# A change to a kernel

A Trainium2 kernel in raw Bass. Each change is traced through the code before it is run; then its result is given, and at the end why.

## The inputs

From the reference program:

~~~python
D_MODEL = 1024
BATCH = 1
SEQ = 512
DEPTH = 4
DEC_BATCH = 8
DEC_SEQ = 1
PAST_LEN = 256
PAGE_SIZE = 128
N_MIXERS = 3
POOL_WINDOWS = (2, 4, 8, 16)
N_POOL_GROUPS = len(POOL_WINDOWS)
POOL_GROUP = D_MODEL // N_POOL_GROUPS
POOL_HIST = max(POOL_WINDOWS) - 1
CONV_WIDTH = 31
CONV_HIST = CONV_WIDTH - 1
N_HEADS = 8
HEAD_DIM = D_MODEL // N_HEADS
QK_DIM = HEAD_DIM // 2
D_FF = -(-8 * D_MODEL // (3 * 256)) * 256
QBLOCK = 128
NORM_EPS = 1e-6
MASK_VALUE = -1e30
N_POOL_LAYERS = len(range(0, DEPTH, N_MIXERS))
N_CONV_LAYERS = len(range(1, DEPTH, N_MIXERS))
N_ATTN_LAYERS = len(range(2, DEPTH, N_MIXERS))
kernel_name = "pool_conv_diffattn_hybrid_step"
~~~

The reference program's inputs, by name, type and shape:

~~~text
x_prompt: float32 [1, 512, 1024]
x_sample: float32 [8, 1, 1024]
state_pool: float32 [2, 8, 15, 1024]
state_conv: float32 [1, 8, 30, 1024]
cache_k: float32 [1, 20, 128, 8, 2, 64]
cache_v: float32 [1, 20, 128, 8, 128]
page_table: int32 [8, 2]
norm_mix: float32 [4, 1024]
norm_ffn: float32 [4, 1024]
pool_w: float32 [2, 4, 256, 256]
pool_scale: float32 [2, 1024]
conv_w_in: float32 [1, 1024, 2048]
conv_b_in: float32 [1, 2048]
conv_dw: float32 [1, 31, 1024]
conv_dw_b: float32 [1, 1024]
conv_ln_g: float32 [1, 1024]
conv_ln_b: float32 [1, 1024]
conv_w_out: float32 [1, 1024, 1024]
conv_b_out: float32 [1, 1024]
attn_w_qkv: float32 [1, 1024, 3072]
attn_q_norm: float32 [1, 64]
attn_k_norm: float32 [1, 64]
attn_lq1: float32 [1, 64]
attn_lk1: float32 [1, 64]
attn_lq2: float32 [1, 64]
attn_lk2: float32 [1, 64]
attn_subln: float32 [1, 128]
attn_w_o: float32 [1, 1024, 1024]
ffn_w_gate: float32 [4, 1024, 2816]
ffn_w_up: float32 [4, 1024, 2816]
ffn_w_down: float32 [4, 2816, 1024]
~~~

## The kernel

This version passes the check below. Parts that the changes do not touch are left out, as marked.

~~~python
import math
from contextlib import ExitStack
import numpy as np
import concourse.bass as bass
from concourse import mybir
F32 = mybir.dt.float32
F32R = mybir.dt.float32r
I32 = mybir.dt.int32
ALU = mybir.AluOpType
ACT = mybir.ActivationFunctionType
AX = mybir.AxisListType
P = 128
D = 1024
KT = D // P
SEQ, DEC = 512, 8
T = SEQ + DEC
HALF = T // 2
# ... lines 18 to 22 left out
HIST_P, HIST_C, TAPS = 15, 30, 31
# ... lines 24 to 100 left out
DVE_TILES, POOL_TILES, PE_TILES = (1, 3), (0, 2), (4, 5, 6, 7)
SHIFTS, ROUNDS = 4, 8
ZW = SEQ + SHIFTS * (ROUNDS - 1)
TAPS_IN_LOOP = (0, 4, 10, 17, 23, 30, 46, 62)
PRODUCTS_IN_LOOP = (4, 12, 20, 28, 36, 44, 56, 62)
BY_SP = 8
# ... lines 107 to 135 left out
def trunk_step(nc, x_prompt, x_sample, state_pool, state_conv, cache_k, cache_v, page_table,
# ... lines 137 to 143 left out
    with ctx:
# ... lines 145 to 165 left out
        sq = fixed("sq", [P, 2, T])
# ... lines 167 to 171 left out
        avg = fixed("avg", [P, P])
# ... lines 173 to 254 left out
        conv = take("conv", [P, KT, T])
# ... lines 256 to 270 left out
        def shift(j, f):
            s, c = divmod(f, 4)
            n = ZW if s < SHIFTS - 1 else ZW - SHIFTS
            return glu_z[j % 2][32 * s:32 * s + 32, c, 0:n], glu[32 * c:32 * c + 32, PE_TILES[j], s:s + n]
# ... lines 275 to 330 left out
        acc = nc.alloc_psum_tensor("acc", [P, 4, 512], F32)
# ... lines 332 to 335 left out
        def sem(name):
            return ctx.enter_context(nc.semaphore(name))
# ... lines 338 to 355 left out
        ready0 = sem("ready0")
        stored, moved, last_stored = sem("stored"), sem("moved"), sem("last_stored")
        act_seq, dve_seq, pool_seq = sem("act_seq"), sem("dve_seq"), sem("pool_seq")
        mix_hi_ok, mix_lo_ok = sem("mix_hi_ok"), sem("mix_lo_ok")
        glu_ready, gate_ready = sem("glu_ready"), sem("gate_ready")
        conv_dve_ready, conv_pe_ready, conv_s_ready = sem("conv_dve_ready"), sem("conv_pe_ready"), sem("conv_s_ready")
# ... lines 362 to 368 stand in the diff
        nsq_ready, nrm_ready, nrm_ln, nrm_exp = sem("nsq_ready"), sem("nrm_ready"), sem("nrm_ln"), sem("nrm_exp")
        qkn_ready, t_ready, t_taken = sem("qkn_ready"), sem("t_ready"), sem("t_taken")
        qk_ready, s_taken, max_ready, exp_done, a_ready, at_ready, at_taken, pv_done = (
            sem(n) for n in ("qk_ready", "s_taken", "max_ready", "exp_done", "a_ready", "at_ready", "at_taken", "pv_done"))
# ... lines 373 to 390 left out
        XS = ((xn0, xn0_hi, xn0_lo, slice(0, 4)), (xn0, xn0_hi, xn0_lo, slice(4, 8)), (xt, xt_hi, xt_lo, 1),
# ... lines 392 to 400 left out
        def block_bank(J, b):
            return (pair[:, J % 2, 0:HALF], bank6[:, 0:HALF], None, acc[:, 2, 0:HALF], None, acc[:, 3, 0:HALF], None)[b if b % 2 else 0]
# ... lines 403 to 410 left out
        def smp_bank(q):
            return acc[:, 1, :] if q else bank7[:]
        def halves(t):
            return t.rearrange("p (h c) -> p h c", h=2)
        def sample_taps(k):
            return vec[:, V_DW:V_DW + TAPS * KT].rearrange("p (w k) -> p k w", k=KT)[:, k].unsqueeze(2)\
                .to_broadcast([P, KT // 2, DEC, TAPS])
        def sample_bias(k):
            return vec[:, V_DWB + k.start:V_DWB + k.stop].unsqueeze(2).to_broadcast([P, KT // 2, DEC])
        TP = {"start": 0, "conv": 12, "pool1": 18, "end": 34}
        @block.sync
        def _(sp):
            def into_raw(slot, src, cols):
                sp.dma_start(raw[:, slot, 0:cols].rearrange("p (k c) -> p k c", c=src.shape[-1]), src).then_inc(landed[slot], 16)
            def load(n, src, cols=1024):
                if n.start >= 4:
                    sp.wait_ge(split_lo, n.start - 3)
                into_raw(raw_of(n).slot(4), src, cols)
# ... lines 429 to 433 left out
            def load_ffn(layer):
                base = UNIT[f"ffn{layer}"]
                base_load = raw_of(At(base)).start
                def gate_up(g, f):
                    return tiles((ffn_w_gate, ffn_w_up)[g][layer], 0, KT, slice(f * P, (f + 1) * P))
                def down_tile(half, d):
                    k0, k1 = ((0, 6), (6, FH))[d % 2]
                    return tiles(ffn_w_down[layer], FH * half + k0, FH * half + k1, slice(d // 2 * P, (d // 2 + 1) * P))
# ... lines 442 to 462 left out
            for rows in (slice(0, DEC), slice(96, P)):
# ... lines 464 to 468 left out
            load_ffn(0)
            def shifted(j):
                i = PE_TILES[j]
# ... lines 472 to 478 stand in the diff
            for i in range(KT):
                for half in range(2):
                    table[i][half] = sp.value_load(page_table[i:i + 1, half:half + 1], min_val=0, max_val=cache_k.shape[1] - 1)
                    load(At(UNIT["conv_in"] + 2 * i + half), tiles(conv_w_in[0], 0, KT, slice(half * D + i * P, half * D + (i + 1) * P)))
# ... lines 483 to 488 left out
                    for s in range(SHIFTS):
                        for c in range(4):
                            sp.dma_start(taps_z[32 * s:32 * s + 32, c], taps_t[32 * c:32 * c + 32, s]).then_inc(taps_in, 16)
# ... lines 492 to 499 stand in the diff
                    sp.dma_start(dst[:, j, :], cache[0, bass.ds(table[b][j], 1)].rearrange("o p h d -> p (o h d)")).then_inc(landed_sem, 16)
            ck = cache_k.rearrange("l n p h c d -> l n p h (c d)")
            for h in range(HEADS):
                for j in range(3):
                    load(At(UNIT["qkv"] + 3 * h + j), tiles(attn_w_qkv[0], 0, KT, slice(j * D + h * P, j * D + (h + 1) * P)))
# ... lines 505 to 509 left out
            for i in range(4):
                load(At(UNIT["w_o"] + i), tiles(attn_w_o[0], 0, KT, slice(i * P, (i + 1) * P)))
# ... lines 512 to 528 left out
            for i in range(4, KT):
                load(At(UNIT["w_o"] + i), tiles(attn_w_o[0], 0, KT, slice(i * P, (i + 1) * P)))
# ... lines 531 to 546 left out
        def _(pe):
            def half_products(m, h, w_tile, s, k_hi, k_lo, start, stop):
                b = 2 * m.slot(2) + h
                for t, (w, v) in enumerate(((w_hi[s], k_hi), (w_hi[s], k_lo), (w_lo[s], k_hi))):
                    last = pe.matmul(acc[:, b, 0:HALF], w[:, w_tile * P:(w_tile + 1) * P],
                                     v[:, h * HALF:(h + 1) * HALF],
# ... lines 553 to 558 left out
            def unit(n, m, hi, lo, k0=0, k1=KT, kn_=KT, before=None):
                pe.wait_ge(split_lo, (n + 1).v)
                if k0 == 0 and (m.i is not None or m.start >= 2):
                    pe.wait_ge(evacuated, (m + -1).v)
                for k in range(k0, k1):
                    if before is not None:
# ... lines 565 to 567 left out
            def means(r):
                pe.wait_ge(sq_added, 8 * r)
                pe.wait_ge(rstd_ready, r)
                for h in range(2):
                    last = pe.matmul(pair[:, h, 0:HALF], avg[:], sqacc[:, h * HALF:(h + 1) * HALF], start=True, stop=True)
# ... lines 573 to 581 left out
            def batch(b, parts, dst=None):
                if b >= 2:
                    pe.wait_ge(tp_taken, b - 1)
                to = bank[b % 2]
# ... lines 586 to 589 left out
            def token_means():
# ... lines 591 to 594 left out
                pe.matmul(pair[0:DEC, 1, 8:10], sqacc[:, SEQ:T], avg[:, 0:2], start=True, stop=True).then_inc(mean_ready, 1)
# ... lines 596 to 602 left out
            def pool(q):
                u, m0, mix = UNIT[f"pool{q}"], TILE[f"pool{q}"], MIX[f"pool{q}"]
                x_tok = POOL_IN[q][0]
                def bands(m):
# ... lines 607 to 612 left out
                    cols = slice(m * P, (m + 1) * P)
# ... lines 614 to 620 left out
                def samples():
                    pe.matmul(smp_bank(q)[:, 0:DEC], avg[0:DEC, :], smp_diag[:], start=True, stop=True).then_inc(smp_full, 1)
# ... lines 623 to 692 left out
            def start_tile(n, k, to, taken):
                if taken:
                    pe.wait_ge(tp_taken, taken)
                for b in range(4):
                    pe.wait_ge(rows_in[b], 16)
                    last = pe.transpose(to[:, b * P:(b + 1) * P], x_rows[:, b, k * P:(k + 1) * P], ident)
# ... lines 699 to 705 left out
            def ffn(layer):
# ... lines 707 to 710 left out
                def block(J, b):
# ... lines 712 to 715 left out
                    for k in range(4):
                        cols = slice(k * P, (k + 1) * P)
                        for t, (w, v) in enumerate(((hi, x_hi), (hi, x_lo), (lo, x_hi))):
                            last = pe.matmul(block_bank(J, b), w[:, cols], v[:, k, :], start=k + t == 0 and b in (0, 1, 3, 5),
# ... lines 720 to 762 left out
            def turn_tile(layer, m0, m):
# ... lines 764 to 766 left out
                for b in range(4):
                    last = pe.transpose(bank6[:, b * P:(b + 1) * P], src[:, b * P:(b + 1) * P], ident)
                last.then_inc(tp_full, 1)
                pe.wait_ge(tp_taken, tb)
# ... lines 771 to 779 stand in the diff
                        last = pe.matmul(to[32 * c:32 * c + 32, :], diag_z[j % 3][0:rows, r, c, :],
                                         glu_z[j % 2][0:rows, c, SHIFTS * r:SHIFTS * r + SEQ], start=r == 0, stop=r == ROUNDS - 1)
                last.then_inc(tile_stacked, 1)
            def conv_mixer():
                u, m0 = UNIT["conv_in"], TILE["conv_in"]
                for i in range(KT):
                    for half in range(2):
# ... lines 787 to 791 left out
                        if n == 12:
                            pe.wait_ge(tp_taken, TP["conv"] + 4)
# ... lines 794 to 796 left out
                    if i in (1, 2):
                        pe.wait_ge(hist_in, 48)
                        for b in range(2 * i - 2, 2 * i):
                            batch(TP["conv"] + b, [(240 * k + 120 * t, chist_rows[:, t, (2 * b + k) * P:(2 * b + k + 1) * P])
                                                   for k in range(2) for t in range(2)])
                pe.wait_ge(conv_dve_ready, 1)
                stacked(2, pair[:, 0, :])
                pe.wait_ge(glu_ready, KT)
# ... lines 805 to 836 stand in the diff
                    for h in range(2):
                        last = pe.matmul(pair[:, h, 0:HALF], avg[:], glu[:, k, h * HALF:(h + 1) * HALF],
                                         start=k == 0, stop=k == KT - 1)
                last.then_inc(cvar, 1)
# ... lines 841 to 844 left out
                for k in range(KT + 2):
                    for i, t in ((0, k), (1, k - 2)):
                        if 0 <= t < KT:
                            if i == 0:
                                pe.wait_ge(mix_hi_ok, MIX["conv"] + t + 1)
                                for w in (w_hi, w_lo):
                                    for h in range(2):
                                        pe.matmul(acc[:, h, 0:HALF], w[0][:, t * P:(t + 1) * P], mix_hi[:, t, h * HALF:(h + 1) * HALF],
                                                  start=t == 0 and w is w_hi, stop=False)
                                pe.wait_ge(mix_lo_ok, MIX["conv"] + t + 1)
                                for h in range(2):
                                    last = pe.matmul(acc[:, h, 0:HALF], w_hi[0][:, t * P:(t + 1) * P],
                                                     mix_lo[:, t, h * HALF:(h + 1) * HALF], start=False, stop=t == KT - 1)
# ... lines 858 to 863 left out
            def attention():
                u, m0 = UNIT["qkv"], TILE["qkv"]
                pe.wait_ge(consts_in, 16)
                def stats(i):
# ... lines 868 to 875 left out
                    for t in range(2):
                        last = pe.matmul(pair[:, t, 0:HALF], blk, sq[:, 0, t * HALF:(t + 1) * HALF], start=True, stop=True)
# ... lines 878 to 959 left out
                pe.wait_ge(tp_taken, TP["conv"] + 6)
# ... lines 961 to 975 left out
                for h in range(HEADS + 2):
                    def mid():
# ... lines 978 to 989 left out
                    def mid():
# ... lines 991 to 1005 left out
                    def mid():
# ... lines 1007 to 1089 left out
        def _(act):
# ... lines 1091 to 1095 left out
            def split(n, cols=1024):
                q = raw_of(n)
                act.wait_ge(landed[q.slot(4)], (q.turn(4).v + 1) * 16)
                if n.start >= 2:
                    act.wait_ge(units_done, (n + -1).v)
                act.activation(w_hi[n.slot(2)][:, 0:cols], raw[:, q.slot(4), 0:cols], ACT.Copy).then_inc(split_hi, 1)
            def squares(r, m, c):
                if r > 1 or m.start >= 2:
                    act.wait_ge(sq_added, m.v + (8 * r - 9))
                act.activation(sq[:, c % 2, :], tile_of(x, m), ACT.Square).then_inc(sq_ready, 1)
# ... lines 1106 to 1200 left out
            def ffn(layer):
# ... lines 1202 to 1228 left out
                def copy_begun(J, b):
# ... lines 1230 to 1234 left out
                    act.activation(begun[b // 2][:], pair[:, J % 2, 0:HALF], ACT.Copy).then_inc(begun_ok, 1)
# ... lines 1236 to 1265 left out
                def join(j, ahead, last):
                    J, f = PAIRS * layer + j, PLAIN + j
                    for b in range(7):
                        if b == 6:
# ... lines 1270 to 1272 left out
                            act.activation(silu2[:, HALF:T], silu2[:, HALF:T], ACT.Silu).then_inc(sg_ready, 1)
# ... lines 1274 to 1290 left out
                def down_first():
                    for c in range(KT):
                        n = At(u + DOWN[0] + 2 * c)
                        if c + 1 < KT:
                            split(n + 2, 768)
                            split(n + 3, 640)
# ... lines 1297 to 1306 left out
                def down(i):
                    for c in range(4):
                        n, m = at(u + DOWN[1] + 2 * c, 8, i), at(c, 4, i)
                        last = i != 0 and c == 3 if layer >= 2 else False
                        if n.i is not None or n.start + 2 < UNITS:
                            split(n + 2, 1024 if layer < 2 and c == 3 or last else 768)
# ... lines 1313 to 1316 left out
                        if n.i is not None or n.start + 3 < UNITS:
                            split(n + 3, 1024 if layer < 2 and c == 3 or last else 640)
                        if layer < 2 or layer == 2 and m.start < KT - 1:
                            updated(r + 1, m0 + DOWN_M[1], m, c, gain)
                for half in range(2):
                    for j in PAIRS_OF[half]:
                        last = j == PAIRS_OF[half][-1]
                        def ahead(b):
                            if not last:
                                high(j + 1, b)
                            elif b in (4, 6):
                                split(At(u + DOWN[half] + b // 2 - 2), (768, 640)[b // 2 - 2])
# ... lines 1329 to 1341 left out
            def take_turned(layer, m):
                tb = TP["pool1" if layer == 2 else "end"] + 2 * m
                cols = slice(m * P, (m + 1) * P)
                if layer == 2:
                    take_batch(tb, x_turned[:, :, cols], bank6[:, :].rearrange("p (b c) -> p b c", b=4))
                    take_batch(tb + 1, xs_l[:, cols], bank7[0:DEC, 0:P])
# ... lines 1348 to 1350 left out
            def conv_mixer():
# ... lines 1352 to 1355 left out
                def products(f0, f1):
                    for f in range(f0, min(f1, TAPS * len(POOL_TILES))):
                        t, w = divmod(f, TAPS)
                        i = POOL_TILES[t]
                        if w == 0:
                            act.wait_ge(glu_ready, i + 1)
                            act.activation(conv[:, i, 0:SEQ], glu[:, i, 0:SEQ], ACT.Identity, scale=tap(0, i),
                                           bias=vec[:, V_DWB + i:V_DWB + i + 1]).then_inc(prod_ready, 1)
                        else:
                            p = (TAPS - 1) * t + w - 1
                            if p >= 3:
                                act.wait_ge(prod_added, p - 2)
                            act.activation(prod_p[:, p % 3, :], glu[:, i, w:w + SEQ], ACT.Copy, scale=tap(w, i)).then_inc(prod_ready, 1)
                def take_sum(j, summed):
                    k = PE_TILES[j]
# ... lines 1371 to 1382 stand in the diff
                        take_sum(1, bank7)
                    act.wait_ge(evacuated, m0 + 2 * i + 2)
                    if i >= 2:
                        act.wait_ge(glu_ready, i - 1)
                    act.activation(gate_s[:, i % 2, :], act_in[:, 1, :], ACT.Sigmoid,
                                   bias=vec[:, V_BIN + KT + i:V_BIN + KT + i + 1]).then_inc(gate_ready, 1)
                    if i in (1, 2):
# ... lines 1390 to 1401 stand in the diff
                take_sum(2, pair[:, 0, :])
                take_sum(3, acc[:, 2, :])
                for k in range(KT):
                    act.wait_ge(cent, k + 1)
                    act.activation(glu[:, k, 0:T], conv[:, k, :], ACT.Square).then_inc(csq, 1)
                act.wait_ge(cvar, 1)
                step(act.activation(halves(lnb[:]), pair[:, :, 0:HALF], ACT.Ln, bias=eps[:]))
                act.activation(sq[:, 0, :], lnb[:], ACT.Exp, scale=-0.5).then_inc(crstd, 1)
                for k in range(KT):
                    act.wait_ge(cnorm, k + 1)
                    act.activation(conv[:, k, :], glu[:, k, 0:T], ACT.Silu, scale=vec[:, V_LNG + k:V_LNG + k + 1],
                                   bias=vec[:, V_LNB + k:V_LNB + k + 1]).then_inc(cact, 1)
                    act.wait_ge(cact, k + 1)
                    act.activation(mix_hi[:, k, :], conv[:, k, :], ACT.Copy).then_inc(mix_hi_ok, 1)
                for i in range(KT):
                    split(At(UNIT["conv_out"] + i + 2))
                    updated(3, TILE["conv_out"], At(i), i, V_FFN + 8)
            def attention():
                u, m0 = UNIT["qkv"], TILE["qkv"]
                token_scale(4)
                def norm(i, dst):
                    act.wait_ge(nrm_ready, i + 1)
                    act.activation(halves(dst[:]), pair[:, :, 0:HALF], ACT.Ln, bias=eps[:]).then_inc(nrm_ln, 1)
                    act.wait_ge(nrm_ln, i + 1)
                    act.activation(dst[:], dst[:], ACT.Exp, scale=-0.5).then_inc(nrm_exp, 1)
                def square(i, src, m):
# ... lines 1428 to 1430 left out
                    act.activation(sq[:, 0, :], src[:], ACT.Square).then_inc(nsq_ready, 1)
# ... lines 1432 to 1445 left out
                def take_keys(i):
                    for n in range(3 * i, min(3 * i + 2, KEY_BANKS)):
                        act.wait_ge(keys_turned, n + 1)
                        b, p = divmod(n, 4)
                        act.activation(k_place[b][:, :, 2 * p * P:2 * (p + 1) * P], acc[:, n % 4, :].rearrange("p (j c) -> p j c", j=2),
                                       ACT.Copy).then_inc(keys_act, 1)
                def take_head(h):
# ... lines 1453 to 1455 left out
                    act.activation(mix_hi[:, h, 0:SEQ], acc[:, TURN_BANK[h], :], ACT.Copy, scale=sub_gain[:]).then_inc(mix_hi_ok, 1)
                for h in range(HEADS + 2):
                    n = At(u + 3 * h)
                    g = h - 1
                    if h < HEADS:
                        split(n + 2)
                    if 1 <= h <= HEADS:
# ... lines 1463 to 1465 left out
                        for j, to in enumerate((k_tok, v_tok)):
                            act.activation(to[:, g % 2], pair[:, j, :].rearrange("p (b c) -> p b c", b=4), ACT.Copy).then_inc(t_taken, 1)
# ... lines 1468 to 1558 left out
        def _(dve):
# ... lines 1560 to 1564 left out
            def split(n, cols=1024):
                dve.wait_ge(split_hi, (n + 1).v)
                if n.start >= 2:
                    dve.wait_ge(units_done, (n + -1).v)
                dve.tensor_tensor(w_lo[n.slot(2)][:, 0:cols], raw[:, raw_of(n).slot(4), 0:cols],
                                  w_hi[n.slot(2)][:, 0:cols].bitcast(F32), ALU.subtract).then_inc(split_lo, 1)
# ... lines 1571 to 1578 left out
            def pool(q):
# ... lines 1580 to 1586 left out
                def update(m):
# ... lines 1588 to 1594 left out
                    dve.scalar_tensor_tensor(halves(x[:, m, :]), accumulator(At(m0 + m)), vec[:, s:s + 1], halves(x[:, m, :]),
                                             ALU.mult, ALU.add).then_inc(evacuated, 1)
# ... lines 1597 to 1608 left out
                if q == 0:
                    for b in range(2, 4):
                        dve.wait_ge(rows_in[b], 16)
                        dve.tensor_tensor_reduce(out=ss_junk[:, b, :], in0=x_rows[:, b, :], in1=x_rows[:, b, :], scale=1.0, scalar=0.0,
                                                 op0=ALU.mult, op1=ALU.add, accum_out=tok[:, SS + b:SS + b + 1]).then_inc(ss_ready, 1)
# ... lines 1614 to 1684 left out
            def ffn(layer):
# ... lines 1686 to 1691 left out
                def scaled(k):
                    g = vec[:, V_FFN + 8 * layer + k:V_FFN + 8 * layer + k + 1]
                    for h, to in enumerate((xn0, xn1)):
                        cols = slice(h * HALF, (h + 1) * HALF)
# ... lines 1696 to 1703 left out
                def w_sum_2(j):
# ... lines 1705 to 1710 left out
                    dve.tensor_tensor(w_sum[:, 0, :], up[:, 0:512], up[:, 512:1024], ALU.add).then_inc(w_summed, 1)
# ... lines 1712 to 1727 left out
                for c in range(PLAIN):
# ... lines 1729 to 1747 left out
                    if c == 1:
                        dve.wait_ge(x_scaled, layer + 1)
                        dve.wait_ge(stored, 16 * STORED[("pool0", "conv", "attn", "pool1")[layer]])
                        for to, a, b, made in ((xt[:, 0], xn1[:, 0:4], xn0[:, 0:4], 0), (xt[:, 1], xn1[:, 4:8], xt[:, 0], 1),
# ... lines 1752 to 1754 left out
                            dve.tensor_tensor(to, a, b, ALU.subtract).then_inc(x_summed, 1)
# ... lines 1756 to 1779 left out
                def join(j, ahead, last):
                    J, f = PAIRS * layer + j, PLAIN + j
                    gate_0, only_t1, gate_1 = (block_bank(J, b) for b in (1, 3, 5))
                    for b in range(7):
                        dve.wait_ge(blk_done, 7 * J + b + 1)
                        if b == 1:
                            dve.wait_ge(begun_ok, 3 * J + 1)
                            dve.wait_ge(h_ready, FT * layer + f)
                            dve.tensor_tensor(silu2[:, 0:HALF], gate_0, begun[0][:], ALU.add).then_inc(joined, 1)
                        if b == 3:
                            dve.wait_ge(begun_ok, 3 * J + 2)
                            dve.tensor_tensor(with_t1[:], only_t1, begun[1][:], ALU.add).then_inc(joined, 1)
                        if b == 4:
                            dve.wait_ge(begun_ok, 3 * J + 3)
                            dve.tensor_tensor(up_1, only_t1, begun[2][:], ALU.add).then_inc(joined, 1)
                        if b == 5:
                            dve.wait_ge(joined, 4 * J + 2)
                            dve.tensor_tensor(silu2[:, HALF:T], gate_1, with_t1[:], ALU.add).then_inc(joined, 1)
                        if b == 6:
# ... lines 1799 to 1801 left out
                            dve.tensor_tensor(h2[:, 0:HALF], block_bank(J, 6), silu2[:, 0:HALF], ALU.mult).then_inc(h_ready, 1)
# ... lines 1803 to 1812 left out
                def down_first():
                    for c in range(KT):
# ... lines 1815 to 1824 left out
                        dve.tensor_tensor(halves(x[:, c, :]), accumulator(At(c)), halves(x[:, c, :]), ALU.add).then_inc(evacuated, 1)
                        if c + 1 < KT:
                            split(n + 3, 640)
# ... lines 1828 to 1831 left out
                def down(i):
                    for c in range(4):
                        n, m = at(u + DOWN[1] + 2 * c, 8, i), at(c, 4, i)
                        last = i != 0 and c == 3 if layer >= 2 else False
                        if n.i is not None or n.start + 2 < UNITS:
                            split(n + 2, 1024 if layer < 2 and c == 3 or last else 768)
                        dve.wait_ge(units_done, (n + 2).v)
                        out = tile_of(x, m) if layer < 3 else x_out[:, c, :]
                        dve.tensor_tensor(halves(out), accumulator(At(c)), halves(tile_of(x, m)), ALU.add)\
                           .then_inc(evacuated, 1)
                        if n.i is not None or n.start + 3 < UNITS:
                            if layer == 2 and n.i is None and m.start == KT - 1:
                                dve.wait_ge(sq_ready, 48)
                                dve.wait_ge(sq_added, 47)
                                dve.tensor_tensor(sqacc[:], sqacc[:], sq[:, 1, :], ALU.add).then_inc(sq_added, 1)
                            split(n + 3, 1024 if layer < 2 and c == 3 or last else 640)
                        if gain is not None:
                            next_low(XIN[r + 1], m, gain)
                for half in range(2):
                    for j in PAIRS_OF[half]:
                        last = j == PAIRS_OF[half][-1]
                        def ahead(b):
                            if not last:
                                low(j + 1, b)
                            elif b in (4, 6):
                                split(At(u + DOWN[half] + b // 2 - 2), (768, 640)[b // 2 - 2])
# ... lines 1858 to 1868 left out
            def conv_mixer():
# ... lines 1870 to 1874 left out
                step(dve.tensor_copy(by_shift[:, 0:ROUNDS - 1], vec[:, V_DW:V_DW + n].rearrange(
                    "p (r s i) -> p r s i", r=ROUNDS - 1, s=SHIFTS)[:, :, :, PE_TILES[0]:KT]))
                step(dve.memset(by_shift[:, ROUNDS - 1], 0.0))
                dve.tensor_copy(by_shift[:, ROUNDS - 1, 0:SHIFTS - 1], vec[:, V_DW + n:V_DW + TAPS * KT].rearrange(
                    "p (s i) -> p s i", s=SHIFTS - 1)[:, :, PE_TILES[0]:KT]).then_inc(taps_ready, 1)
                def taps(f0, f1):
                    for f in range(f0, f1):
                        t, w = divmod(f, TAPS)
                        i = DVE_TILES[t]
                        tap = vec[:, V_DW + w * KT + i:V_DW + w * KT + i + 1]
                        tap_sum = pair[:, t % 2, :]
                        out = conv[:, i, 0:SEQ] if w == TAPS - 1 else tap_sum
                        if w == 0:
                            ins = dve.tensor_scalar(out, glu[:, i, 0:SEQ], tap, vec[:, V_DWB + i:V_DWB + i + 1], ALU.mult, ALU.add)
                        else:
                            ins = dve.scalar_tensor_tensor(out, glu[:, i, w:w + SEQ], tap, tap_sum, ALU.mult, ALU.add)
                        if w < TAPS - 1:
                            step(ins)
                        else:
                            ins.then_inc(conv_dve_ready, 1)
                for i in range(KT):
                    n = At(u + 2 * i)
                    dve.wait_ge(units_done, (n + 1).v)
                    if i:
# ... lines 1899 to 1909 stand in the diff
                                             gate_s[:, i % 2, :], ALU.add, ALU.mult).then_inc(glu_ready, 1)
# ... lines 1911 to 1922 stand in the diff
                step(dve.tensor_copy(hist_c[:, k, :, HIST_C], glu[:, k, HIST_C + SEQ:HIST_C + T]))
                step(dve.tensor_tensor(prod_s[:], hist_c[:, k], sample_taps(k), ALU.mult))
                step(dve.tensor_reduce(conv[:, k, SEQ:T], prod_s[:], AX.X, ALU.add))
                dve.tensor_tensor(conv[:, k, SEQ:T], conv[:, k, SEQ:T], sample_bias(k), ALU.add).then_inc(conv_s_ready, 1)
                k = slice(0, 4)
# ... lines 1928 to 1937 stand in the diff
                dve.wait_ge(crstd, 1)
                for j in range(KT + 2):
                    if j < KT:
                        dve.tensor_tensor(glu[:, j, 0:T], conv[:, j, :], sq[:, 0, :], ALU.mult).then_inc(cnorm, 1)
                    if j >= 2:
                        k = j - 2
                        dve.wait_ge(mix_hi_ok, MIX["conv"] + k + 1)
                        dve.tensor_tensor(mix_lo[:, k, :], conv[:, k, :], mix_hi[:, k, :].bitcast(F32), ALU.subtract).then_inc(mix_lo_ok, 1)
                u = UNIT["conv_out"]
                for i in range(KT):
                    dve.wait_ge(units_done, u + i + 1)
                    dve.scalar_tensor_tensor(halves(x[:, i, :]), accumulator(At(i)), vec[:, V_BOUT + i:V_BOUT + i + 1],
                                             halves(x[:, i, :]), ALU.add, ALU.add).then_inc(evacuated, 1)
                    split(At(u + i + 2))
                    next_low(XIN[3], At(i), V_FFN + 8)
            def attention():
                u, m0 = UNIT["qkv"], TILE["qkv"]
                dve.wait_ge(rstd_ready, 5)
                def project(h, j, dst):
# ... lines 1957 to 1965 left out
                    split(n + 2)
                def maxima(g, piece):
# ... lines 1968 to 1971 left out
                    for off, i in PIECES[piece]:
                        for c in range(2):
                            w, j = (i + 1) * P, i % 2
                            last = dve.tensor_tensor_reduce(
                                out=s_buf[:, c, off:off + w], in0=pair[:, c, off:off + w], in1=bias_h[:, g % 2, SEQ - w:SEQ],
                                scale=1.0, scalar=-3e38, op0=ALU.add, op1=ALU.max, accum_out=row_scl[:, c, j:j + 1])
# ... lines 1978 to 1980 left out
                def weights(g, piece):
# ... lines 1982 to 1991 left out
                    for off, i in PIECES[piece]:
                        w, j = (i + 1) * P, i % 2
                        dve.wait_ge(dve_seq, seq[0])
                        last = dve.scalar_tensor_tensor(a_buf[:, off:off + w], s_buf[:, 0, off:off + w], row_inv[:, 0, j:j + 1],
                                                        t_buf[:, off:off + w], ALU.mult, ALU.add)
                    last.then_inc(a_ready, 1)
                def take_output(g):
# ... lines 1999 to 2006 left out
                    dve.tensor_reduce(o_ss[:, :, g], o_sq[:].rearrange("p (b c) -> p b c", b=4), AX.X, ALU.add)\
# ... lines 2008 to 2129 left out
                for i in range(KT):
                    dve.wait_ge(units_done, u + i + 1)
                    dve.tensor_tensor(halves(x[:, i, :]), accumulator(At(i)), halves(x[:, i, :]), ALU.add).then_inc(evacuated, 1)
# ... lines 2133 to 2143 left out
        def _(pool_e):
            def add_squares(r):
                for m in range(KT - (r == 6)):
                    pool_e.wait_ge(sq_ready, 8 * r + m - 7)
                    if m == 0:
                        if r > 1:
                            pool_e.wait_ge(mean_ready, r - 1)
                        pool_e.tensor_copy(sqacc[:], sq[:, 0, :]).then_inc(sq_added, 1)
                    else:
                        pool_e.wait_ge(sq_added, 8 * r + m - 8)
                        pool_e.tensor_tensor(sqacc[:], sqacc[:], sq[:, m % 2, :], ALU.add).then_inc(sq_added, 1)
# ... lines 2155 to 2173 left out
            pool_e.memset(avg[:], 1.0 / D).then_inc(ready0, 1)
# ... lines 2175 to 2197 left out
            for q in range(2):
# ... lines 2199 to 2211 left out
                for t, i in enumerate(POOL_TILES):
                    out = conv[:, i, 0:SEQ]
                    for w in range(1, TAPS):
                        p = (TAPS - 1) * t + w - 1
                        if t == 1 and w in DIAGONALS_AT:
# ... lines 2217 to 2219 left out
                            if j == 3:
                                pool_e.wait_ge(tile_stacked, 1)
                            diagonals(j)
                        pool_e.wait_ge(prod_ready, TAPS * t + w + 1)
                        if w > 1:
                            pool_e.wait_ge(prod_added, p)
                        pool_e.tensor_tensor(out, out, prod_p[:, p % 3, :], ALU.add).then_inc(prod_added, 1)
                k = slice(0, 4)
                pool_e.wait_ge(glu_ready, KT)
                pool_e.wait_ge(tp_taken, TP["conv"] + 4)
                pool_e.wait_ge(prod_added, (TAPS - 1) * len(POOL_TILES))
                step(pool_e.tensor_copy(hist_c[:, k, :, HIST_C], glu[:, k, HIST_C + SEQ:HIST_C + T]))
                pool_e.tensor_tensor(prod_s0[:], hist_c[:, k], sample_taps(k), ALU.mult).then_inc(smp_tapped, 1)
# ... lines 2233 to 2237 left out
                def save(dst, h, src):
                    to = dst[:].rearrange("p (g u h) -> p h u g", g=4, u=4)
                    pool_e.tensor_copy(to[:, h, 0:2, :], src[:, SEQ:T].rearrange("p (u g) -> p u g", u=2)).then_inc(saved_s, 1)
                pool_e.wait_ge(consts_in, 16)
                pool_e.wait_ge(stored, 16 * STORED["conv"])
                step(pool_e.memset(q_cols[:], 0.0))
                pool_e.wait_ge(units_done, UNIT["qkv"])
                for h in range(HEADS + 1):
                    if h < HEADS:
                        if h >= 2:
                            pool_e.wait_ge(s_taken, 3 * (h - 1))
                        pool_e.tensor_scalar(bias_h[:, h % 2, :], const[:, C_DIST:C_DIST + SEQ], 2.0 ** -(h + 1) / SCALE, 0.0,
                                             ALU.mult, ALU.add).then_inc(bias_ready, 1)
# ... lines 2251 to 2315 left out
~~~

## The check

Each version is built for the chip and then run in the instruction-level simulator with its race detector on. The run must end, and the outputs must be finite and agree with the reference within bounds. A version can fail by a data race, a semaphore race, a deadlock, NaN or inf, wrong values, a read of memory that it has not written, or a refusal by the build. The simulator fills memory that was never written with NaN and refuses most reads of bytes that still belong to an earlier tile. The race detector takes semaphore waits and drains, with what follows from them, as order. Queue order serves between TensorE's matmuls and transposes, except in the row-tile case below; on another engine it does not order a compute instruction's write after an earlier compute instruction's read, whatever the distance. It also counts as data races, when nothing orders them, two engines on one PSUM bank and 32-partition quadrant, reads included; two matmuls from different row tiles of one tiling mode into one bank and quadrant; and two Pool instructions in which different Q7 cores both read or both write the same 16 partitions, the cores being counted from each operand's start partition. A wait on an engine's compute instruction covers its earlier compute instructions. Most reads of SBUF or PSUM bytes last written under another tensor's name are refused, padding included.

## Change 1, to the kernel above

~~~diff
--- before.py
+++ after.py
@@ -362,7 +362,7 @@
         prod_ready, prod_added = sem("prod_ready"), sem("prod_added")
         glu_in_act = sem("glu_in_act")
         taps_ready, taps_in, glu_in = sem("taps_ready"), sem("taps_in"), [sem(f"glu_in{n}") for n in range(2)]
-        conv_summed, smp_tapped = sem("conv_summed"), sem("smp_tapped")
+        smp_tapped = sem("smp_tapped")
         diag_ready, tile_stacked = sem("diag_ready"), sem("tile_stacked")
         cmean, cent, csq, cvar, crstd, cnorm, cact = (
             sem(n) for n in ("cmean", "cent", "csq", "cvar", "crstd", "cnorm", "cact"))
@@ -472,7 +472,7 @@
                 sp.wait_ge(glu_ready, i + 1)
                 if j >= 2:
                     sp.wait_ge(tile_stacked, j - 1)
-                for f in range(16 if j < 3 else BY_SP):
+                for f in range(16 if j < 2 else BY_SP):
                     to, src = shift(j, f)
                     sp.dma_start(to, src).then_inc(glu_in[j % 2], 16)
             table = [[None, None] for b in range(DEC)]
@@ -492,8 +492,8 @@
             shifted(0)
             for i in range(KT):
                 load(At(UNIT["conv_out"] + i), tiles(conv_w_out[0], 0, KT, slice(i * P, (i + 1) * P)))
-                if i in (1, 3, 5):
-                    shifted((i + 1) // 2)
+                if i in (1, 3, 4):
+                    shifted((1, 3, 4).index(i) + 1)
             load_ffn(1)
             def page(dst, cache, b, landed_sem):
                 for j in range(2):
@@ -771,9 +771,9 @@
                 pe.transpose(bank7[0:DEC, 0:P], src[:, SEQ:T], ident).then_inc(tp_full, 1)
             def stacked(j, to):
                 pe.wait_ge(diag_ready, j + 1)
-                pe.wait_ge(glu_in[j % 2], 256 * (j // 2) + 16 * (16 if j < 3 else BY_SP))
-                if j == 3:
-                    pe.wait_ge(glu_in_act, 16 * (16 - BY_SP))
+                pe.wait_ge(glu_in[j % 2], 256 * (j // 2) + 16 * (16 if j < 2 else BY_SP))
+                if j >= 2:
+                    pe.wait_ge(glu_in_act, 16 * (16 - BY_SP) * (j - 1))
                 for r in range(ROUNDS):
                     rows = P if r < ROUNDS - 1 else 32 * (SHIFTS - 1)
                     for c in range(4):
@@ -805,32 +805,35 @@
                 pe.wait_ge(conv_pe_ready, 2)
                 for b in range(2):
                     tails(TP["conv"] + 4 + b, glu, SEQ, TAIL_C, b)
-                def mean_of(src, h):
-                    return pe.matmul(acc[:, h, 0:HALF], avg[:], src[:, h * HALF:(h + 1) * HALF],
-                                     start=src is sources[0], stop=src is last_tile)
-                sources = [conv[:, 4, :], conv[:, 5, :], conv[:, 2, :], conv[:, 6, :], sq[:, 1, :]]
-                last_tile = conv[:, KT - 1, :]
-                mean_of(sources[0], 0)
-                mean_of(sources[1], 0)
-                pe.wait_ge(prod_added, (TAPS - 1) * len(POOL_TILES))
-                mean_of(sources[2], 0)
+                MEAN_ORDER = (4, 0, 1, 5, 6, 2, 3, 7)
+                def mean_of(i):
+                    for h, cols in ((0, slice(0, HALF)), (1, slice(HALF, SEQ))):
+                        pe.matmul(acc[:, h, 0:cols.stop - cols.start], avg[:], conv[:, i, cols],
+                                  start=i == MEAN_ORDER[0], stop=i == MEAN_ORDER[-1])
+                def sample_means():
+                    for i in range(KT):
+                        last = pe.matmul(acc[:, 1, SEQ - HALF:HALF], avg[:], conv[:, i, SEQ:T], start=i == 0, stop=i == KT - 1)
+                    return last
+                pe.wait_ge(prod_added, TAPS - 1)
+                for i in MEAN_ORDER[0:4]:
+                    mean_of(i)
                 stacked(3, acc[:, 2, :])
                 pe.wait_ge(conv_pe_ready, 3)
-                mean_of(sources[3], 0)
-                pe.wait_ge(conv_summed, 2)
-                mean_of(sources[4], 0)
+                mean_of(MEAN_ORDER[4])
+                pe.wait_ge(prod_added, (TAPS - 1) * len(POOL_TILES))
+                mean_of(MEAN_ORDER[5])
+                pe.wait_ge(conv_dve_ready, 2)
+                mean_of(MEAN_ORDER[6])
                 pe.wait_ge(rstd_ready, 3)
                 pe.wait_ge(conv_pe_ready, 4)
-                mean_of(last_tile, 0)
+                mean_of(MEAN_ORDER[7])
                 u, m0 = UNIT["conv_out"], TILE["conv_out"]
                 pe.wait_ge(split_hi, u + 1)
                 def filler(n):
                     for k in range(n):
                         pe.matmul(acc[:, 3, 0:HALF], w_hi[0][:, k % KT * P:(k % KT + 1) * P], xin_hi[:, k % KT, 0:HALF], start=True, stop=True)
-                pe.wait_ge(conv_summed, 4)
-                for src in sources:
-                    mean_of(src, 1)
-                mean_of(last_tile, 1).then_inc(cmean, 1)
+                pe.wait_ge(conv_s_ready, 2)
+                sample_means().then_inc(cmean, 1)
                 filler(8)
                 for k in range(KT):
                     pe.wait_ge(csq, k + 1)
@@ -1371,12 +1374,19 @@
                     act.wait_ge(tile_stacked, j + 1)
                     act.activation(conv[:, k, 0:SEQ], summed[:], ACT.Identity,
                                    bias=vec[:, V_DWB + k:V_DWB + k + 1]).then_inc(conv_pe_ready, 1)
+                def copies(j, f0, f1):
+                    act.wait_ge(glu_ready, PE_TILES[j] + 1)
+                    act.wait_ge(tile_stacked, j - 1)
+                    for f in range(f0, f1):
+                        to, src = shift(j, f)
+                        act.dma_start(to, src).then_inc(glu_in_act, 16)
                 for i in range(KT):
                     n = At(u + 2 * i)
                     split(n + 2)
                     if i:
                         products(PRODUCTS_IN_LOOP[i - 1], (PRODUCTS_IN_LOOP[i - 1] + PRODUCTS_IN_LOOP[i]) // 2)
-                    split(n + 3)
+                    if i < KT - 1:
+                        split(n + 3)
                     if i == 6:
                         take_sum(0, bank6)
                     if i == 7:
@@ -1390,12 +1400,17 @@
                         for b in range(2 * i - 2, 2 * i):
                             take_batch(TP["conv"] + b, hist_c[:, 2 * b:2 * b + 2, :, 0:HIST_C],
                                        bank[b % 2][:, 0:480].rearrange("p (k b j) -> p k b j", k=2, b=DEC))
-                    products((PRODUCTS_IN_LOOP[i - 1] + PRODUCTS_IN_LOOP[i]) // 2 if i else 0, PRODUCTS_IN_LOOP[i])
-                act.wait_ge(glu_ready, KT)
-                act.wait_ge(tile_stacked, 2)
-                for f in range(BY_SP, 16):
-                    to, src = shift(3, f)
-                    act.dma_start(to, src).then_inc(glu_in_act, 16)
+                    f0 = (PRODUCTS_IN_LOOP[i - 1] + PRODUCTS_IN_LOOP[i]) // 2 if i else 0
+                    if i == 6:
+                        products(f0, f0 + 2)
+                        copies(2, BY_SP, BY_SP + 4)
+                        products(f0 + 2, f0 + 4)
+                        copies(2, BY_SP + 4, 16)
+                        f0 += 4
+                    if i == 7:
+                        split(n + 3)
+                        copies(3, BY_SP, 16)
+                    products(f0, PRODUCTS_IN_LOOP[i])
                 act.wait_ge(stored, 16 * STORED["pool0"])
                 for b in range(2):
                     take_batch(TP["conv"] + 4 + b, stage[0:TAIL_C, 512 * b:512 * b + 512], bank[b % 2][0:TAIL_C, :])
@@ -1899,11 +1914,16 @@
                         dve.wait_ge(glu_ready, i)
                     dve.tensor_tensor(halves(act_in[:, 0, :]), accumulator(At(0)), halves(rstd[:]), ALU.mult).then_inc(evacuated, 1)
                     split(n + 2)
-                    if i >= 2:
-                        taps(TAPS_IN_LOOP[i - 1], (TAPS_IN_LOOP[i - 1] + TAPS_IN_LOOP[i]) // 2)
+                    mid = (TAPS_IN_LOOP[i - 1] + TAPS_IN_LOOP[i]) // 2 if 2 <= i < KT - 1 else TAPS_IN_LOOP[i - 1]
+                    if 2 <= i < KT - 1:
+                        taps(TAPS_IN_LOOP[i - 1], mid)
                     dve.wait_ge(units_done, (n + 2).v)
                     dve.tensor_tensor(halves(act_in[:, 1, :]), accumulator(At(1)), halves(rstd[:]), ALU.mult).then_inc(evacuated, 1)
-                    split(n + 3)
+                    if i < KT - 1:
+                        split(n + 3)
+                    else:
+                        taps(mid, mid + 1)
+                        mid += 1
                     dve.wait_ge(gate_ready, i + 1)
                     dve.wait_ge(evacuated, m0 + 2 * i + 1)
                     dve.scalar_tensor_tensor(glu[:, i, HIST_C:HIST_C + T], act_in[:, 0, :], vec[:, V_BIN + i:V_BIN + i + 1],
@@ -1911,12 +1931,9 @@
                     if i >= 1:
                         if i == 1:
                             dve.wait_ge(glu_ready, i + 1)
-                        taps((TAPS_IN_LOOP[i - 1] + TAPS_IN_LOOP[i]) // 2 if i >= 2 else 0, TAPS_IN_LOOP[i])
-                dve.wait_ge(prod_added, TAPS - 1)
-                dve.wait_ge(conv_dve_ready, 2)
-                dve.tensor_tensor(sq[:, 1, 0:SEQ], conv[:, 0, 0:SEQ], conv[:, 1, 0:SEQ], ALU.add).then_inc(conv_summed, 1)
-                dve.wait_ge(conv_summed, 1)
-                dve.tensor_tensor(sq[:, 1, 0:SEQ], sq[:, 1, 0:SEQ], conv[:, 3, 0:SEQ], ALU.add).then_inc(conv_summed, 1)
+                        if i == KT - 1:
+                            split(n + 3)
+                        taps(mid if i >= 2 else 0, TAPS_IN_LOOP[i])
                 dve.wait_ge(glu_ready, KT)
                 dve.wait_ge(tp_taken, TP["conv"] + 4)
                 k = slice(4, KT)
@@ -1928,10 +1945,6 @@
                 dve.wait_ge(smp_tapped, 1)
                 step(dve.tensor_reduce(conv[:, k, SEQ:T], prod_s0[:], AX.X, ALU.add))
                 dve.tensor_tensor(conv[:, k, SEQ:T], conv[:, k, SEQ:T], sample_bias(k), ALU.add).then_inc(conv_s_ready, 1)
-                dve.wait_ge(conv_s_ready, 2)
-                dve.tensor_tensor(sq[:, 1, SEQ:T], conv[:, 0, SEQ:T], conv[:, 1, SEQ:T], ALU.add).then_inc(conv_summed, 1)
-                dve.wait_ge(conv_summed, 3)
-                dve.tensor_tensor(sq[:, 1, SEQ:T], sq[:, 1, SEQ:T], conv[:, 3, SEQ:T], ALU.add).then_inc(conv_summed, 1)
                 dve.wait_ge(cmean, 1)
                 for k in range(KT):
                     dve.tensor_tensor(halves(conv[:, k, :]), halves(conv[:, k, :]), acc[:, 0:2, 0:HALF], ALU.subtract).then_inc(cent, 1)
~~~

### Trace

1. The diff in order.
 - Semaphores: `conv_summed` is dropped.
 - `shifted(j)` on SP: tile 2 now gets 8 copies instead of 16, on `glu_in[0]`.
 - `shifted(3)` moves from after conv_out load 5 to after load 4.
 - `stacked`: new `glu_in` counts, and `glu_in_act` is waited for j = 2 and 3.
 - PE means: new order, banks acc 0 and acc 1, samples in acc 1 columns 252:260.
 - ACT: new `copies`, placed in the loop at i = 6 and i = 7; `split(n + 3)` moves at i = 7; the old copies after the loop go.
 - DVE: taps and `split(n + 3)` move at i = 7; the sums into `sq[:, 1]` and their waits go.

2. SP counts. `glu_in[0]` gets 16 × 16 = 256 for j = 0 and 8 × 16 = 128 for j = 2. The wait for j = 2 is 256·1 + 128 = 384, which agrees. `glu_in[1]` gets 256 and 128, and j = 3 waits 384. Could a j = 2 increment help the j = 0 wait? `sp.wait_ge(tile_stacked, j - 1)` holds the j = 2 copies until `stacked(0)` has finished, so its wait has passed. The parity split keeps tiles 0 and 1 on separate semaphores.

3. SP order. `(1, 3, 4).index(i) + 1` gives 1, 2, 3. With u = `UNIT["conv_in"]`, and taking conv_out to follow it at u + 16, load 4 is unit u + 20 and waits `split_lo` u + 17, met by DVE's `split(n + 2)` at i = 7. `shifted(3)` then waits `glu_ready` 8 and `tile_stacked` 2. Load 5 waits for the split of u + 17, which DVE now does right after `glu_ready` 8, with ACT's half before `copies(3)`. No circle appears here.

4. ACT at i = 6. `copies(2, 8, 12)` waits `glu_ready` 7 and `tile_stacked` 1. The latter was already taken by `take_sum(0, bank6)`. DVE reaches `glu_ready` 7 after `gate_ready` 7, which ACT has given, and its `split(n + 3)` needs the ACT split given earlier in the trip. Products: f0 = (44 + 56) // 2 = 50, giving 50–52, 52–54, then 54–56; none is lost. Eight DMAs go out, total 128 on `glu_in_act`.

5. ACT at i = 7. `split(n + 3)` follows the gate, then `copies(3, 8, 16)` waits `glu_ready` 8 and `tile_stacked` 2, then products 59–62. `take_sum(1, bank7)` has already waited `tile_stacked` 2. Eight more DMAs go out, bringing `glu_in_act` to 256. No hang.

6. Does anything separate the two sets of increments on `glu_in_act`? PE's wait in `stacked(2)` is `16 * (16 - BY_SP) * (j - 1)` = 128; in `stacked(3)` it is 256. The second needs all sixteen DMAs and is sound. The first is meant to count the eight tile-2 DMAs. `copies(3)` waits `act.wait_ge(tile_stacked, j - 1)` = 2, which means `stacked(0)` and `stacked(1)` are done. It says nothing of `stacked(2)`, which raises the count to 3.

7. Could another wait hold `copies(3)` back? `glu_ready` 8 comes from DVE after the last conv_in unit and the gate; neither needs `stacked(2)`. In `conv_mixer` PE calls `stacked(2, pair[:, 0, :])` after the loop and after `conv_dve_ready` 1. That tap, f = 30, falls in DVE trip 6, since `TAPS_IN_LOOP[5]` = 30. So PE may stand at its 128 wait while ACT has issued all sixteen DMAs. ACT itself nowhere in the printed lines waits on `glu_in_act`.

8. Does the queue close it? All sixteen are issued from ACT. The Trainium skill's DMA page states that completion is not FIFO per issuing engine, and that two DMAs in flight sharing one semaphore let a later one's early engine completions fill an earlier one's count. So seven tile-2 DMAs plus 16 increments from tile-3 DMAs meet 128. `stacked(2)` would then read `glu_z[0]` with one piece not landed. In the unchanged code only tile 3 used this semaphore, with one full total. The suspicion stands: the 128 wait can be met by different increments.

9. Buffers of the copies. Tile 2 writes `glu_z[0]`, whose earlier reader `stacked(0)` is covered by `tile_stacked` 1; tile 3 writes `glu_z[1]`, covered by 2. SP and ACT write disjoint f ranges, 0–7 and 8–15. The sources in `glu` are overwritten by ACT's Square only after `cent`, hence after `cmean`, `stacked(3)` and its full 256 wait.

10. PE means. Tiles 4, 5: `conv_pe_ready` 2. Tile 0: `prod_added` 30. Tile 1: `conv_dve_ready` 1. Tile 6: `conv_pe_ready` 3. Tile 2: `prod_added` 60. Tile 3: `conv_dve_ready` 2. Tile 7: `conv_pe_ready` 4. Each source is waited for. Bank acc 1 was last read by DVE before `glu_ready` 8, which PE has waited (`pe.wait_ge(glu_ready, KT)`).

11. Shapes: HALF = 260, so h = 1 takes columns 260:512, 252 wide. The samples go to 252:260, 8 wide, matching DEC. Could their `start` at i = 0 harm the prompt sums? It clears bits in the bank, not data, and the prompt group has stopped, so columns 0:252 keep their values. `conv_s_ready` 2 covers both DVE sample halves.

12. DVE. At i = 7 mid = 46; taps 46–47 then 47–62 complete the 62. For i = 1 the range starts at 0. The removed waits `prod_added` 30, `conv_dve_ready` 2 and `conv_s_ready` 2 served sums that are gone; PE now takes those waits. DVE's later subtraction into `conv` is held by `cmean`.

13. Weighing. One fault is left: `glu_in_act` counts tiles 2 and 3 without order between tile 3's increments and PE's 128 wait. It shows in the ordering alone, whatever the timing of a run. The matching unordered read of `glu_z[0]` is its consequence. Space shrinks nowhere and no hang was found. The forecast is a semaphore race on `glu_in_act`.

Verdict before the run: it fails with a semaphore race (chance of passing: 8 in 100).

### Result

The version failed with a semaphore race.

~~~text
SemaphoreRace: Activation (I-19540) increments semaphore 160:glu_in_act from 128 to 144 and is not ordered after PE (I-5477)'s wait for it >= 128, which can be met by Activation (I-19503) (incremented it to 16), Activation (I-19504) (incremented it to 32), Activation (I-19505) (incremented it to 48), Activation (I-19506) (incremented it to 64), Activation (I-19513) (incremented it to 80), Activation (I-19514) (incremented it to 96), Activation (I-19515) (incremented it to 112), Activation (I-19516) (incremented it to 128) and also by Activation (I-19504) (incremented it to 32), Activation (I-19505) (incremented it to 48), Activation (I-19506) (incremented it to 64), Activation (I-19513) (incremented it to 80), Activation (I-19514) (incremented it to 96), Activation (I-19515) (incremented it to 112), Activation (I-19516) (incremented it to 128) and this update: on hardware the wait may pa
~~~

## Trying a fix

Steps 6 to 8 found it. Activation's I-19503 to I-19516 are the eight `copies(2)` increments up to 128; I-19540, from 128 to 144, is the first of `copies(3)`; I-5477 is PE's wait in `stacked(2)`. Tile 3 needs its own semaphore.

~~~diff
--- before.py
+++ after.py
@@ -361,5 +361,5 @@
         conv_dve_ready, conv_pe_ready, conv_s_ready = sem("conv_dve_ready"), sem("conv_pe_ready"), sem("conv_s_ready")
         prod_ready, prod_added = sem("prod_ready"), sem("prod_added")
-        glu_in_act = sem("glu_in_act")
+        glu_in_act = [sem(f"glu_in_act{n}") for n in range(2)]
         taps_ready, taps_in, glu_in = sem("taps_ready"), sem("taps_in"), [sem(f"glu_in{n}") for n in range(2)]
         smp_tapped = sem("smp_tapped")
@@ -774,5 +774,5 @@
                 pe.wait_ge(glu_in[j % 2], 256 * (j // 2) + 16 * (16 if j < 2 else BY_SP))
                 if j >= 2:
-                    pe.wait_ge(glu_in_act, 16 * (16 - BY_SP) * (j - 1))
+                    pe.wait_ge(glu_in_act[j % 2], 16 * (16 - BY_SP))
                 for r in range(ROUNDS):
                     rows = P if r < ROUNDS - 1 else 32 * (SHIFTS - 1)
@@ -1380,5 +1380,5 @@
                     for f in range(f0, f1):
                         to, src = shift(j, f)
-                        act.dma_start(to, src).then_inc(glu_in_act, 16)
+                        act.dma_start(to, src).then_inc(glu_in_act[j % 2], 16)
                 for i in range(KT):
                     n = At(u + 2 * i)
~~~

Each semaphore now receives exactly 8 × 16 = 128 from one tile, and PE waits for that full total, so no foreign increment can fill it. One semaphore is added while `conv_summed` was dropped, so the count stays at that of the passing kernel. No wait is added, hence no new circle. What remains is a left-out use of `glu_in_act`, or a second fault in the new mean order or the moved splits that the first one hid. Chance of passing: 86 in 100.

The patched version passed the check.

The pass confirms that one semaphore per tile clears the race, and it showed no second fault; the patched version was not run on a chip. The patch cures the fault: each wait counts one tile's full 128. It adds no wait, so `copies(3)` may still be in flight before `stacked(2)`, and no part of the change is given up. It costs one more semaphore. By the rule below, a wait on ACT for `glu_in_act` 128 before `copies(3)` would also order tile 3's increments, with the one semaphore kept, but it would hold `copies(3)` until tile 2's ACT copies had landed; that was not run.

## Why change 1 failed

For a wait for at least a count, an increment that it did not count is safe when it is ordered after the wait, or after the increments that the wait counted. Tile 3's increments had neither order. The basis is in the Trainium skill's DMA page: completion is not FIFO per issuing engine, and each in-flight slot needs its own semaphore. Before the change only tile 3 used `glu_in_act`, with one wait for its full total. By that page a chip could be harmed too: the matmuls could read an unlanded piece of `glu_z[0]` (not run).

The trace in hindsight. The forecast was right, and steps 6 to 8 decided it. Recounted and holding: tap 30 in trip 6 in step 7. Step 3 rested on an assumed place for conv_out after conv_in, in left-out lines. The unordered read of `glu_z[0]` in step 13 follows from the same wait, and the patched version does not have it. Its pass also settles the doubts on deadlock, the new mean order and the sample columns, as far as the simulator goes.

To carry over. When a semaphore that counted one batch of DMAs starts to count two, check that the second batch is issued only after the wait for the first has passed, or after all the increments which that wait counts have arrived. Otherwise add such an order, wait for the full total of both batches, or give each batch its own semaphore, even when one engine issues both.
